# A change to a kernel

A Trainium2 kernel in raw Bass. Each change is traced through the code before it is run; then its result is given, and at the end why.

## The inputs

From the reference program:

~~~python
D_MODEL = 1024
BATCH = 1
SEQ = 512
DEPTH = 1
GRID_W = 64
CTX_LEN = 256
N_MOD = 6
DIFF_HEADS = 4
DIFF_DH = 64
DIFF_VD = 2 * DIFF_DH
ATTN_WIDTH = DIFF_HEADS * DIFF_VD
HY_WIDTH = D_MODEL - ATTN_WIDTH
HY_ORDER = 2
HY_DIRS = 2
HY_EMB_DIM = 33
HY_BANDS = (HY_EMB_DIM - 1) // 2
HY_FILTER_ORDER = 64
HY_DECAY_TARGET = 1e-2
HY_FAST_DECAY_PCT = 0.3
HY_SLOW_DECAY_PCT = 1.5
Q_COLS = DIFF_HEADS * 2 * DIFF_DH
K_COLS = Q_COLS
V_COLS = ATTN_WIDTH
HY_COLS = (HY_ORDER + 1) * HY_WIDTH
IN_COLS = Q_COLS + K_COLS + V_COLS + HY_COLS
MIX_WIDTH = ATTN_WIDTH + HY_WIDTH
D_FF = 2816
SHORT_CONV = 3
ROPE_BASE = 10000.0
QBLOCK = 128
EPS = 1e-6
F32 = jnp.float32
MEM_LEN = 256
MIX_WIDTH_2 = D_MODEL
HGRN_WIDTH = MIX_WIDTH_2 // 2
MLSTM_WIDTH = MIX_WIDTH_2 - HGRN_WIDTH
HGRN_HEADS = 4
HGRN_HEAD_DIM = HGRN_WIDTH // HGRN_HEADS
MLSTM_HEADS = 4
MLSTM_HEAD_DIM = MLSTM_WIDTH // MLSTM_HEADS
CONV_WIDTH = 5
XATTN_HEADS = 4
XATTN_HEAD_DIM = D_MODEL // XATTN_HEADS
CHUNK = 64
def setup_inputs(seed=0):
    out = dict(first_inputs(seed))
    for name, value in second_inputs(seed + 1).items():
        if name != "x":
            out[name + "_2"] = value
    return out
def setup_inputs(seed=0):
    import zlib
    import numpy as np
    out = dict(_drawn_inputs(seed))
    spreads = {}
    factors = {'norm_mix': 8.0,
     'norm_ffn': 8.0,
     'lam_q1': 8.0,
     'lam_k1': 8.0,
     'lam_q2': 3.715,
     'lam_k2': 24.747,
     'subln': 8.0,
     'hy_conv_b': 8.0,
     'hy_freq': 8.0,
     'hy_norm': 8.0,
     'ffn_conv_b': 8.0,
     'norm_xattn_2': 8.0,
     'norm_mem_2': 7.825,
     'hgrn_norm_2': 2.779,
     'mlstm_conv_b_2': 8.0,
     'mlstm_norm_2': 3.15,
     'norm_mlp_2': 6.518}
    for name, (base, spread) in spreads.items():
        noise = np.random.default_rng([zlib.crc32(name.encode()), seed]).standard_normal(out[name].shape)
        drawn = base * np.exp(spread * noise) if base else spread * noise
        out[name] = __import__('jax').numpy.asarray(drawn.astype(out[name].dtype))
    for name, factor in factors.items():
        out[name] = (out[name] * factor).astype(out[name].dtype)
    return out
~~~

## The kernel

This version passes the check below. Parts that the changes do not touch are left out, as marked.

~~~python
import math
from contextlib import ExitStack
import concourse.bass as bass
from concourse import mybir
import numpy as np
F32 = mybir.dt.float32
I32 = mybir.dt.int32
ALU = mybir.AluOpType
ACT = mybir.ActivationFunctionType
AX = mybir.AxisListType.X
P = 128
D = 1024
L = 512
# ... lines 14 to 16 left out
NT = L // P
# ... lines 18 to 173 left out
    j += [f"out3_{m}" for m in range(KD)]
    j += ["norm_mlp"]
    for q in range(MQ):
        j += [f"mup_{n}" for n in range(MH * q, MH * q + MH)]
        j += [f"mdown_{n}" for n in range(KD * q, KD * q + KD)]
    j += ["norm_fin"]
    return {n: i for i, n in enumerate(j)}
def level_group(n, m):
    m -= n % 3 == 0
    return 3 * n + m if 0 <= m < 3 else None
def hgrn_groups():
    out = []
    for hp in range(2):
        hs = (2 * hp, 2 * hp + 1)
        out.append([f"lv_{h}_0" for h in hs])
        for bs in LEVELS:
            out.append([f"lv_{h}_{bs}" for h in hs])
        out.append([f"lv_{h}_256" for h in hs] + [f"lv_{h}_512_{n}" for h in hs for n in range(2)])
    return out
def slab_plan():
    s = [(f"mod", n, f"mods_{n // 2}") for n in range(4)]
    s += [("k", 0, "kct_1"), ("q", 0, "q_3"), ("v", 0, f"v_{V_ORDER[-1]}")]
    s += [("hy", n, f"hy_{4 * n + 3}") for n in range(3)]
    s += [("mod", n, f"mod_{n}") for n in range(8, 12)]
    s += [("out", n, f"out_{4 * n + 3}") for n in range(2)]
    for half in range(2):
        a = FFH[0] // 2 * half
        s += [("up", n, f"up_{4 * n + 3}") for n in range(a, a + FFH[half] // 2)]
        s += [("down", n, f"down_{2 * n + 1}") for n in range(4 * half, 4 * half + 4)]
    s += [(f"in2", n, f"{k}_3") for n, k in enumerate(["hq", "ff", "fb"] + PROJECTIONS)]
    s += [("out2", n, f"out2_{4 * n + 3}") for n in range(2)]
    s += [("xk", n, f"xkt_{n}_1") for n in range(2)] + [("xv", n, f"xv_{n}_1") for n in range(2)]
    s += [("xq", n, f"xq_{4 * n + 3}") for n in range(2)]
    s += [("xo", n, f"out3_{4 * n + 3}") for n in range(2)]
    for q in range(MQ):
        s += [(kind, n, f"{kind}_{4 * n + 3}") for kind in ("mup", "mdown") for n in (2 * q, 2 * q + 1)]
    return {(k, n): (i, last) for i, (k, n, last) in enumerate(s)}, [x for x in s]
SPLIT_KINDS = ("k", "v", "q", "out", "up", "down", "out2", "xk", "xv", "xq", "xo", "mup", "mdown")
LOW_TILES = {("out2", 1): 70, ("xk", 0): 32, ("xk", 1): 70, ("xv", 0): 40}
FB_SPLIT = 1
HI_SPLIT = 5
OWN_KEYS = 6
GAINED_LOW = {2: (0, 1), 3: (2,), 5: (3, 4), 6: (5, 6)}
MID_TILES = {0: range(0, 4), 2: range(4, 8)}
IN2_SPLIT = 6
HIGH_HOMES = {1: (32, 40), 3: (54, 74), 4: (58, 70), 5: (54, 50)}
def split_plan(slab_list):
    return {k: i for i, k in enumerate([(k, n) for k, n, _ in slab_list
                                        if k in SPLIT_KINDS or (k == "in2" and n < IN2_SPLIT) or (k, n) == ("hy", 0)])}
def operand_plan():
    rest = [(n, k) for n in ("hx1", "hc", "mix", "ffn", "xg", "hx", "mix2", "mem", "xa", "ao", "mlp") for k in range(KD)]
    return {k: i for i, k in enumerate(rest)}
def norm_plan():
    n = [("norm_x", KD), ("norm_ctx", KD)]
    n += [(f"norm_o_{h}", 1) for h in range(HEADS)]
    n += [("norm_hy", HC)]
    n += [("norm_ffn", KD), ("norm_mix2", KD), ("norm_mid", KD)]
    n += [(f"norm_ho_{h}", 1) for h in range(HEADS)]
    n += [("norm_mem", KD), ("norm_xa", KD), ("norm_mlp", KD), ("norm_fin", KD)]
    out, at = {}, 0
    for name, k in n:
        out[name] = (at, k)
        at += 0 if name == "norm_mlp" else k
    return out
def high_part(v):
    bits = np.ascontiguousarray(v, np.float32).view(np.uint32).astype(np.uint64)
    bits = (bits + 0x7FF + ((bits >> 12) & 1)) & 0xFFFFF000
    return bits.astype(np.uint32).view(np.float32)
def transform_tables():
    def turns(a, b, parts):
        return math.pi * (np.outer(a, b) % (2 * parts)) / parts
    f32 = np.float32
    taps = np.concatenate([np.arange(0, L, 2), np.arange(1, L, 2)])
    half = 2 * np.arange(L // 2) + 1
    odd = np.concatenate([half, 2 * L - half])
    arg = turns(taps, half, 2 * L)
    dft_k = np.concatenate([np.cos(arg), -np.sin(arg)], axis=1).astype(f32)
    arg = turns(2 * np.arange(L // 2) - (L - 1), odd, 4 * L)
    dft_z = np.concatenate([np.cos(arg), -np.sin(arg)], axis=1).astype(f32)
    dft_z_hi = high_part(dft_z)
# ... lines 254 to 260 stand in the diff
    slabs, slab_list = slab_plan()
    norms = norm_plan()
    split_no = split_plan(slab_list)
    operand_no = operand_plan()
    NJ = len(jobs)
    gate_rows = nc.dram_tensor("gate_rows", (64, L), F32).ap()
    x_rest = nc.dram_tensor("x_rest", (P, KD, L), F32).ap()
    with ExitStack() as ctx:
        def sb(name, shape, dt=F32):
            return ctx.enter_context(nc.sbuf_tensor(name, shape, dt))
        sems = {}
        def sem(name):
            if name not in sems:
                sems[name] = ctx.enter_context(nc.semaphore(name))
            return sems[name]
        R32 = mybir.dt.float32r
        W = sb("weight_slots", [P, 2, 4096])
        W_lo = nc.alloc_sbuf_tensor_at("weight_slots_lo", [P, 2, 4096], R32, offset=nc.sbuf_base - 4 * 2 * 4096)
        TILES = 84
        GAP, GAP_AT = 16, 78
        arena = sb("arena", [P, TILES * 512 + GAP])
        arena_at = nc.sbuf_base - 4 * (TILES * 512 + GAP)
        par = sb("params", [P, NPAR])
        con = sb("consts", [P, NCON])
        ones = sb("ones", [P, P])
        hy_par = sb("hy_par", [P, 4])
        silu = sb("silu_c", [P, KD, 38])
        masks = nc.alloc_sbuf_tensor_at("level_masks", [P, len(LEVELS), P], mybir.dt.uint8, offset=nc.sbuf_base - 4 * 32 * KD)
        pick = sb("pick_rows", [P, 8])
        mod = sb("mod", [P, 48, 2])
        gain_x = sb("gain_x", [P, KD])
        gain_c = sb("gain_c", [P, KD])
        gain_f = sb("gain_f", [P, KD])
        gain_mix2 = sb("gain_mix2", [P, KD])
        subln = sb("subln_scaled", [P, 1])
        lam = sb("lam", [P, 4])
        stat = sb("softmax_stats", [P, 2, 16])
        refs = sb("hgrn_refs", [P, 4, 16])
        eps = sb("eps", [P, 1])
        neg_taps = sb("neg_taps", [P, NT + 1])
        pool_note = sb("pool_note", [P, 1])
        mod_note = sb("mod_note", [P, 1])
        rstd = sb("rstd", [P, 512])
        PS = [ctx.enter_context(nc.psum_tensor(f"bank{b}", [P, 512], F32)) for b in range(8)]
        def word_of(a):
            return 512 * a + (GAP if a >= GAP_AT else 0)
        def tiles(a, n):
            return arena[:, word_of(a):word_of(a) + 512 * n].rearrange("p (a b) -> p a b", b=512)
        def parts(name, a, n):
            return nc.alloc_sbuf_tensor_at(name, [P, n, 512], R32, offset=arena_at + 4 * word_of(a))[:]
        def tile(a):
            return arena[:, word_of(a):word_of(a) + 512]
        def words(a, n):
            return arena[:, word_of(a):word_of(a) + n]
        def pc(name, i=0, n=1):
            a = PCOL[name][0] + i
            return par[:, a:a + n]
        def cc(name):
            a, b = CCOL[name]
            return con[:, a:b]
        ident = cc("ident")
        Kdft = tiles(62, 4)
        Bdft = words(56, 8 * 256).rearrange("p (f t) -> p f t", f=8)
        folded = words(12, 4 * 512).rearrange("p (c d t) -> p c d t", c=HC, d=2)
        ctxT = words(66, KD * CTX).rearrange("p (k t) -> p k t", k=KD)
        Kre = [tiles(16 + 9 * o, 4) for o in range(2)]
        Kim = [tiles(20 + 9 * o, 4) for o in range(2)]
        u = tiles(34, 12)
        Psum_f = [tiles(34, 4), tiles(42, 4)]
        Diff_f = [tiles(38, 4), tiles(52, 4)]
        raw = tiles(34, 4)
        rot_a, rot_b = [tile(38), tile(39)], [tile(42), tile(43)]
        mod_ring = [tile(a) for a in (40, 41, 44, 45)]
        mod_acc = mod_row = [tile(24), tile(33)]
        w4 = words(46, 2048)
        kall = words(46, HEADS * KEYS).rearrange("p (m t) -> p m t", m=HEADS)
        qT = tiles(52, 4)
        hc = words(52, KD * CTX).rearrange("p (k t) -> p k t", k=KD)
        delta = words(56, 2048)
        delta_row = words(25, 2048)[0:1, :]
# ... lines 341 to 416 left out
        tri = words(40, 2 * P).rearrange("p (d t) -> p d t", d=2)
        ceiling = tile(40)[:, 2 * P:4 * P].rearrange("p (d t) -> p d t", d=2)
# ... lines 419 to 505 left out
        def _(sp):
# ... lines 507 to 518 left out
            load(neg_taps[:], tables["neg_taps"], "neg_taps")
# ... lines 520 to 541 left out
            load(Kdft, tables["dft_k"].rearrange("(t p) f -> p t f", p=P), "dft_k")
# ... lines 543 to 562 left out
            load(Bdft, tables["idft_y"].rearrange("(f p) t -> p f t", p=P), "idft")
# ... lines 564 to 641 left out
        def _(pe):
# ... lines 643 to 827 left out
            loaded(pe, "dft_k")
# ... lines 829 to 931 left out
            for o in range(2):
# ... lines 933 to 946 left out
                loaded(pe, "dft_z")
                loaded(pe, "dft_z_lo")
# ... lines 949 to 962 left out
                loaded(pe, "idft")
# ... lines 964 to 1363 left out
        def _(act):
# ... lines 1365 to 1443 left out
            loaded(act, "neg_taps")
            def decays(o):
                for i in range(8 * o, 8 * o + 8):
# ... lines 1447 to 1456 left out
                    no_first_tap = {"bias": neg_taps[:, NT:NT + 1]} if (t, d) == (0, 1) else {}
                    A(dec[i % 2], delta[:, 512 * (2 * o + d):512 * (2 * o + d) + 512], ACT.Exp,
                      scale=neg_taps[:, t:t + 1], **no_first_tap).then_inc(sem("dec_ready"), 1)
# ... lines 1460 to 2797 left out
                    else:
                        for m in range(4 * (n - 2) + 1, 4 * (n - 2) + 4):
                            part_out(q, m)
            def part_out(q, m):
                j = j0 + MH + m
                dve.wait_ge(psum_full, j + 1 + 16 * q)
                V.tensor_tensor(xb[:, m, :], PS[j % 8][:], xb[:, m, :], ALU.add).then_inc(psum_free[j % 8], 1)
            with dve.Fori(0, MQ - 1) as q:
                mlp_part(q, False)
            mlp_part(MQ - 1, True)
            for m in range(KD):
                evicted(dve, f"mdown_{KD * (MQ - 1) + m}")
            normalise("norm_fin", lambda k: xb[:, k, :], lambda k: pc("norm_final_2", k), lambda k: hx[:, k, :])
        @block.gpsimd
        def _(pool):
            G = nc.gpsimd
            G.memset(eps[:], EPS)
            G.memset(ones[:], 1.0).then_inc(sem("ones_ready"), 1)
            def load(dst, src, name):
                pool.dma_start(dst, src).then_inc(sem("ld_" + name), 16)
            def add_square(name, k, width=L):
                i = sq_at[name, k]
                acc = tile(norm_acc[name])[:, 0:width]
                pool.wait_ge(sq_ready, i + 1)
                if k > 1:
                    pool.wait_ge(sq_added, sq_count[sq_at[name, k - 1]])
                G.tensor_tensor(acc, acc, sq[i % 2][:, 0:width], ALU.add).then_inc(sq_added, 1)
            def add_squares(name, width=L):
                for k in range(1, norms[name][1] - 1 + (name in ONE_SUM)):
                    add_square(name, k, width)
            s, a, b = slab_halves("k", 0)[0]
            pool.wait_ge(w_hi, 2 * split_no["k", 0] + 1)
            G.tensor_tensor(W_lo[:, s, a:b], W[:, s, a:b], high_half("k", 0, 0).bitcast(F32), ALU.subtract).then_inc(w_lo, 1)
            add_squares("norm_ctx", CTX)
            done(pool, "KOim_1_1")
            for i in range(KD * len(SUMMED_MODS)):
                s, k = divmod(i, KD)
                s += SUMMED_MODS[0]
                if i >= 4:
                    pool.wait_ge(sem("mod_added"), i - 3)
                pool.dma_start(mod_ring[i % 4], io["w_mod"][P * k:P * k + P, 512 * s:512 * s + 512]).then_inc(sem(f"ld_mod_row{i % 4}"), 16)
            done(pool, f"hy_{3 * HC - 1}")
            load(Zdft, tables["dft_z"].rearrange("(t p) f -> p t f", p=P), "dft_z")
            done(pool, f"wt_{HEADS - 1}_{NT - 1}_1")
            load(Zdft_lo, tables["dft_z_lo"].rearrange("(t p) f -> p t f", p=P), "dft_z_lo")
            def spectrum_sums(o):
                for m in range(HC - 1):
                    ta, tb = hyt[m % 2]
                    pool.wait_ge(sem("spec"), 2 * (HC * o + m + 1))
                    G.tensor_tensor(Y[:, m, :], Y[:, m, :], ta, ALU.subtract).then_inc(sem("y_added"), 1)
                    evicted(pool, f"Zre_{o}_{m}")
                    evicted(pool, f"Zim_{o}_{m}")
                    G.tensor_tensor(Y[:, 4 + m, :], Y[:, 4 + m, :], tb, ALU.add).then_inc(sem("y_added"), 1)
            spectrum_sums(0)
            spectrum_sums(1)
            def split_half(kind, n, e):
                s, a, b = slab_halves(kind, n)[e]
                pool.wait_ge(w_hi, 2 * split_no[kind, n] + e + 1)
                G.tensor_tensor(W_lo[:, s, a:b], W[:, s, a:b], W_hi[:, s, a:b].bitcast(F32), ALU.subtract).then_inc(w_lo, 1)
            for e in range(2):
                split_half("out", 0, e)
            done(pool, "y_1_3")
            load(x, io["xT"].rearrange("(k p) t -> p k t", p=P), "x2")
            add_squares("norm_hy")
            add_squares("norm_ffn")
            for m in range(KD):
                done(pool, f"out_{m}")
            G.memset(wgate, 0.0).then_inc(sem("wgate_zero"), 1)
            pool.wait_ge(sem("wgate_zero"), 1)
            for g in range(4):
                with nc.allow_non_contiguous_dma("four gate columns"):
                    pool.dma_start(wgate[:, :, 32 * g:32 * g + 4], io["w_in_2"][:, 4608 + 4 * g:4612 + 4 * g].rearrange(
                        "(k p) c -> p k c", p=P)).then_inc(sem("ld_wgate"), 16)
            for k in range(1, KD):
                for name in ("norm_mid", "norm_mix2"):
                    add_square(name, k)
            done(pool, "ff_3")
            load(masks_f, io["masks"].rearrange("p (n t) -> p n t", t=P), "masks")
            done(pool, "fb_3")
            load(tiles(82, 2), io["bias_rows"].partition_broadcast(P).rearrange("p (a t) -> p a t", a=2), "bias_rows")
# ... lines 2878 to 2884 stand in the diff
                    for n, j in enumerate(range(NT) if d == 0 else range(NT - 1, -1, -1)):
                        own, at = slice(P * j, P * j + P), slice(P * n, P * n + P)
                        if h == 0:
                            if n == 0:
                                pool.wait_ge(sem("D_diag"), d + 1)
                            G.tensor_tensor(mD(0, "fb"[d])[n][:, own], m_diag[d][:, at], tri[:, d, :], ALU.mult).then_inc(sem("D_masked"), 1)
                            continue
                        if n == 0:
                            pool.wait_ge(sem(f"ld_br{h}{d}"), 16)
                        if h == 1:
                            pool.wait_ge(sem("D_masked"), 4 * d + n + 1)
                        else:
                            pool.wait_ge(sem("D_own"), 8 * (h - 2) + 4 * d + n + 1)
                        G.tensor_tensor(m_diag[d][:, at], br_rows[h - 1][d][:, own], ceiling[:, d, :], ALU.add).then_inc(sem("br_masked"), 1)
            pool.wait_ge(sem("D_own"), 8 * (HEADS - 1))
            done(pool, "gcol")
            load(memT, io["memT"].rearrange("(k p) t -> p k t", p=P), "mem")
            for e in range(2):
                split_half("out2", 0, e)
            add_squares("norm_mem", MEM)
            for name in ("norm_xa", "norm_mlp", "norm_fin"):
                add_squares(name)
def columns(v):
    v = np.asarray(v, np.float32).reshape(-1)
    return v.reshape(-1, P).T
def shape_constants():
    f32 = np.float32
    con = np.zeros((P, NCON), f32)
    con[:, slice(*CCOL["ident"])] = np.eye(P)
    p = np.arange(P)
    partner = np.where(p % 32 < 16, p + 16, p - 16)
    swap = np.zeros((P, P), f32)
    swap[partner, p] = 1
    con[:, slice(*CCOL["swap"])] = swap
    s, t = np.meshgrid(p, p, indexing="ij")
    tri = np.concatenate([s <= t, s >= t], axis=1).astype(f32)
    times = np.linspace(0.0, 1.0, L, dtype=f32)
    con[:, slice(*CCOL["neg_t"])] = -times.reshape(NT, P).T
    masks = np.zeros((P, len(LEVELS), P), f32)
    for n, b in enumerate(LEVELS):
        masks[:, n] = (s // b == t // b) & ((s % b < b // 2) != (t % b < b // 2))
    tok = np.arange(L)
    inv = f32(10000.0) ** (-np.arange(16, dtype=f32) / f32(16))
    pos = np.where((p % 64 < 32)[:, None], tok // 64, tok % 64).astype(f32)
    ang = (pos * inv[p % 16][:, None]).astype(f32).astype(np.float64)
    sign = np.where(p % 32 < 16, -1.0, 1.0)[:, None]
    rope = np.concatenate([np.cos(ang), sign * np.sin(ang)]).astype(f32)
    bands = 16
    w = (f32(2.0 * math.pi) * np.arange(L, dtype=f32)[:, None] / f32(L)).astype(f32)
    f = np.linspace(1e-4, bands - 1, bands, dtype=f32)[None, :]
    fw = (f * w).astype(f32).astype(np.float64)
    z = np.concatenate([times[:, None], np.cos(fw), -np.sin(fw)], axis=1).astype(f32)
    fast, slow = math.log(1e-2) / 0.3, math.log(1e-2) / 1.5
    delta = np.abs(np.linspace(fast, slow, 4 * HW, dtype=f32))
    k = np.arange(L)
    arg = 2 * math.pi * (np.outer(k, k) % (2 * L)) / (2 * L)
    nyq = np.where(k % 2, -1.0, 1.0)
    im = -np.sin(arg)
    im[:, 0] = nyq
    dft = np.concatenate([np.cos(arg), im], axis=1).astype(f32)
    weight = np.where(k == 0, 1.0, 2.0)[:, None] / (2 * L)
    ire, iim = weight * np.cos(arg), -weight * np.sin(arg)
    iim[0] = nyq / (2 * L)
    idft = np.concatenate([ire, iim]).astype(f32)
    return {"consts": con, "tri": tri, "masks": masks.reshape(P, -1), "rope": rope, "pos": np.ascontiguousarray(z.T), "delta": delta,
            "dft": dft, "idft": idft}
def kernel(**inputs):
    import concourse.bacc as bacc
    from concourse.bass_utils import run_bass_kernel_spmd
    a = {n: np.asarray(v) for n, v in inputs.items()}
    par = np.zeros((P, NPAR), np.float32)
    def put(name, cols, rows=P):
        lo, hi = PCOL[name]
        par[:rows, lo:hi] = cols
    for name in ("norm_mix", "norm_ffn", "final_norm", "b_mod", "subln", "hy_conv_w", "hy_conv_b", "hy_skip",
                 "hy_norm", "ffn_conv_w", "ffn_conv_b", "norm_mix_2", "norm_xattn_2", "norm_mem_2", "norm_mlp_2",
                 "norm_final_2", "hgrn_norm_2", "mlstm_conv_w_2", "mlstm_conv_b_2", "mlstm_norm_2"):
        put(name, columns(a[name]))
    put("hy_b", np.stack([a["hy_b1"][0], a["hy_b2"][0], a["hy_b3"][0]], 1), 64)
    put("hy_freq", a["hy_freq"].reshape(64, 1), 64)
    put("cc", np.stack([columns(a["c"]), columns(a["c_ctx"])], 2).reshape(P, 16))
# ... lines 2966 to 2974 left out
    arrays = {
        "params": par, "xT": a["x"][0].T, "ctxT": a["ctx"][0].T, "memT": a["mem_2"][0].T,
        "hy_w123": w123, "hy_w4": a["hy_w4"][0],
        "lam": np.concatenate([a[n][0] for n in ("lam_q1", "lam_k1", "lam_q2", "lam_k2")]),
        "bias_rows": np.concatenate([b_in[1536:2048], b_in[3584:4096]]),
# ... lines 2980 to 2989 left out
    return np.ascontiguousarray(r.results[0]["out_T"].T).reshape(1, L, D)
~~~

## The check

Each version is built for the chip and then run in the instruction-level simulator with its race detector on. The run must end, and the outputs must be finite and agree with the reference within bounds. A version can fail by a data race, a semaphore race, a deadlock, NaN or inf, wrong values, a read of memory that it has not written, or a refusal by the build. The simulator fills memory that was never written with NaN and refuses most reads of bytes that still belong to an earlier tile. The race detector takes semaphore waits and drains, with what follows from them, as order. Queue order serves between TensorE's matmuls and transposes, except in the row-tile case below; on another engine it does not order a compute instruction's write after an earlier compute instruction's read, whatever the distance. It also counts as data races, when nothing orders them, two engines on one PSUM bank and 32-partition quadrant, reads included; two matmuls from different row tiles of one tiling mode into one bank and quadrant; and two Pool instructions in which different Q7 cores both read or both write the same 16 partitions, the cores being counted from each operand's start partition. A wait on an engine's compute instruction covers its earlier compute instructions. Most reads of SBUF or PSUM bytes last written under another tensor's name are refused, padding included.

## Change 1, to the kernel above

~~~diff
--- before.py
+++ after.py
@@ -254,7 +254,7 @@
     arg = turns(odd, half, 4 * L)
     idft = (np.concatenate([np.cos(arg), -np.sin(arg)]) / L).astype(f32)
     times = np.linspace(0.0, 1.0, L, dtype=f32)[taps]
-    return {"dft_k": dft_k, "dft_z": dft_z_hi, "dft_z_lo": dft_z - dft_z_hi, "idft_y": idft, "neg_taps": np.concatenate([-times.reshape(NT, P).T, np.where(np.arange(P) == 0, -1e30, 0.0)[:, None]], axis=1).astype(f32)}
+    return {"dft_k": dft_k, "dft_z": dft_z_hi, "dft_z_lo": dft_z - dft_z_hi, "idft_y": idft, "neg_taps": np.concatenate([-times.reshape(NT, P).T, np.where(np.arange(P) == 0, -1000.0, 0.0)[:, None]], axis=1).astype(f32)}
 def two_blocks(nc, io, out_dram):
     tables = {n: nc.inline_tensor(v, name="table_" + n).ap() for n, v in transform_tables().items()}
     jobs = job_plan()
@@ -2878,7 +2878,7 @@
             done(pool, "ho_3")
             load(tri, io["tri"].rearrange("p (d t) -> p d t", d=2), "tri")
             loaded(pool, "tri")
-            G.tensor_scalar(ceiling, tri, 1e30, -1e30, ALU.mult, ALU.add).then_inc(sem("ceiling"), 1)
+            G.tensor_scalar(ceiling, tri, 1e30, -1000.0, ALU.mult, ALU.add).then_inc(sem("ceiling"), 1)
             pool.wait_ge(sem("ceiling"), 1)
             for h in range(HEADS):
                 for d in range(2):
~~~

### Trace

1. Hunk one, in `transform_tables`: the extra column of `neg_taps` (column NT = 4) changes its partition 0 entry from -1e30 to -1000.0. The other 127 entries stay 0.0. The table is still [128, 5] fp32, loaded into `neg_taps` under `ld_neg_taps`. Hunk two, on the Pool queue: the second immediate of the `G.tensor_scalar(ceiling, tri, 1e30, ..., ALU.mult, ALU.add)` changes from -1e30 to -1000.0. It reads `tri` and writes `ceiling`, both in tile 40, and increments `ceiling`. No shape, address or semaphore count moves.

2. Hunk one's reader is `A(dec[i % 2], delta[...], ACT.Exp, scale=neg_taps[:, t:t + 1], **no_first_tap)`, where the bias `neg_taps[:, NT:NT + 1]` is given only when `(t, d) == (0, 1)`. The Trainium skill (ScalarE: Activation LUTs) states that an ACTIVATE computes func(scale * in + bias) in fp32.

3. Trips of that loop: t = 0, d = 0 takes no bias. For t = 0, d = 1, partition 0 holds tap 0, because `taps` starts with `np.arange(0, L, 2)`, whose time is 0.0. Its scale is -0.0, so the argument is 0 * delta + (-1000) = -1000. For t = 3 no bias is given. Question: is exp(-1000) still zero in fp32? The smallest fp32 subnormal is near exp(-103), so the result is 0, as with -1e30. Partitions 1 to 127 still get bias 0. The hunk leaves every decay value as it was.

4. Ordering for hunk one: `load(neg_taps[:], tables["neg_taps"], "neg_taps")` and `loaded(act, "neg_taps")` are both unchanged. The bytes arrive before the first read.

5. Hunk two, operands: `tri` is words 0 to 255 of tile 40, and `ceiling` is words 256 to 511, viewed as [128, 2, 128]. They are disjoint. `loaded(pool, "tri")` precedes the read, and `pool.wait_ge(sem("ceiling"), 1)` follows the write. A finite fp32 immediate in `tensor_scalar` remains the same kind of operand. No race or refusal arises from this line.

6. Hunk two, arithmetic: `tri` comes from `np.concatenate([s <= t, s >= t], axis=1).astype(f32)`, so it is exactly 1.0 or 0.0. Before: 1 * 1e30 - 1e30 = 0 where the entry is kept, and 0 * 1e30 - 1e30 = -1e30 where it is masked. After: 0 * 1e30 - 1000 = -1000 where masked, but 1 * 1e30 - 1000 where kept. The fp32 spacing at 1e30 is about 7.6e22, so 1000 vanishes and the kept entries become 1e30. The additive mask no longer gives zero on the side it has to keep.

7. Where it goes: for h = 0, the `tensor_tensor(..., m_diag[d][:, at], tri[:, d, :], ALU.mult)` uses `tri` and skips `ceiling`. For h = 1, d = 0, n = 0, j = 0, after `ld_br10` reaches 16 and `D_masked` reaches 1, `G.tensor_tensor(m_diag[d][:, at], br_rows[h - 1][d][:, own], ceiling[:, d, :], ALU.add)` writes br + 1e30. For any ordinary br this rounds to 1e30, and br is lost. A middle trip, h = 2, d = 0, n = 2, waits for `D_own` >= 3 and writes the same. The last, h = 3, d = 1, n = 3, j = 0, waits for `D_own` >= 8 + 4 + 3 + 1 = 16 and writes the same. On the diagonal s = t both directions keep the entry, so every 128-row block of heads 1 to 3 is affected.

8. Could a later operation restore the value? The consumer that increments `D_own` is in omitted lines. An addition of a per-partition bias to 1e30 does not bring br back, since its information is already gone. The shape of the code, an additive mask of 0 or -1e30 on a log-domain row in contrast to head 0's multiplicative mask, points to an exponential of `m_diag`. With an argument near 1e30, far above 88.7, fp32 Exp gives +inf. The D entries then multiply scores and feed the sums and normalisation, so inf or inf/inf follows. If the hidden consumer clamped its argument, the values would instead be finite and wrong.

9. Waits and counts: `D_masked`, `D_own`, `br_masked` and `ld_br*` keep their numbers, and data values do not steer any branch here. A deadlock or semaphore race has no new source.

10. Weighing: hunk one is harmless by underflow. Hunk two is a certain numerical fault on every schedule: kept diagonal entries carry 1e30 instead of br. The forecast is infinity from the exponential of heads 1 to 3, ahead of any final comparison. Finite wrong values are the smaller alternative, resting on the unprinted consumer.

Verdict before the run: it produces NaN or inf (chance of passing: 2 in 100).

### Result

The version produced NaN or inf.

~~~text
NonfiniteError: dt.float32@arena_set+9216:[[43024, 128], [1, 128]]_acted has 8256 nonfinite elements, 50.390625%
~~~

## Trying a fix

Steps 6 to 8 found this fault: 8256 is 128 * 129 / 2, the kept triangle with its diagonal, 50.390625% of one 128 by 128 block of the arena. The multiplier in `ceiling` has to match the new -1000.0, so that kept entries cancel to exactly zero.

~~~diff
--- before.py
+++ after.py
@@ -2879,5 +2879,5 @@
             load(tri, io["tri"].rearrange("p (d t) -> p d t", d=2), "tri")
             loaded(pool, "tri")
-            G.tensor_scalar(ceiling, tri, 1e30, -1000.0, ALU.mult, ALU.add).then_inc(sem("ceiling"), 1)
+            G.tensor_scalar(ceiling, tri, 1000.0, -1000.0, ALU.mult, ALU.add).then_inc(sem("ceiling"), 1)
             pool.wait_ge(sem("ceiling"), 1)
             for h in range(HEADS):
~~~

Kept entries become 1 * 1000 - 1000 = 0 exactly, so `br` passes unchanged; masked entries become `br` - 1000. No address, count or wait moves. The remaining risk is a masked exponent that stays above the underflow bound because gate sums inside a 128-token block reach several hundred. That is unlikely, since about 900 would be needed. The bias of `neg_taps` already underflows to zero. Chance of passing: 93 in 100.

The patched version passed the check.

The run confirms the repair in the simulator (the patched version was not run on a chip). The patch cures the fault: 1 * 1000 - 1000 is exactly 0. It keeps both -1000.0 constants and gives up only the size of the multiplier. The forecast's bound of about 900 for a masked exponent rests on left-out lines; the pass shows that -1000 suffices for these inputs, not for every input.

## Why change 1 failed

The deciding rule is fp32 arithmetic applied to the code: in a multiply by a 0/1 triangle followed by an add, the two constants have to cancel where `tri` is 1. Before the change the equal magnitudes 1e30 and -1e30 did so. A chip would be harmed too: by the Trainium skill (GPSIMD Engine Reference), the ordinary elementwise path computes in fp32, so the row values are lost there as well.

The trace in hindsight. The forecast before the run was right. Step 6 decided it, with the cancellation of the two immediates, and step 7 carried it to heads 1 to 3. Step 8 rested on left-out lines: it inferred an exponential from the additive mask. The result settles that doubt as far as an activation giving nonfinite values on as many elements as one block keeps; the function itself is still unprinted. The patched version keeps the -1000.0 entry in `neg_taps` and passes, which agrees with step 3 for this check.

To carry over. When one immediate of a multiply-then-add mask changes, evaluate both mask values in fp32: the kept side has to come to 0, which needs the two constants to cancel, and the masked side has to stay low enough for the operation that reads it. A bias constant used alone can shrink safely as long as the exponential of the whole argument, scale * in + bias, still underflows.
